# Two-layer conditioned transformer trunk with attention, state-space mixing and gated feed-forward

A Trainium2 kernel in Tile, and a series of changes to it. Each change is traced through the code, then its result is given.

The kernel keeps the residual x in SBUF and runs two layers of feed-forward, mixer and feed-forward; activations and weights are split into high and low F32R parts that `mm3` multiplies. Normalisation sums squares with a matmul against `self.rf`, refines a reciprocal root on the Vector engine and spreads it with a second matmul into `rb`. The mixer follows the step string `PROG`, which interleaves projections (`t`), attention (`S`, `T`, `V`), the state-space path (`u`, `U`, `s`, `o`, `b`, `g`) and output partial sums (`e`). Most activation tiles share 39 slots of tag "s", while PSUM results use tags "mm" and "ms". PE instructions keep code order under `manual_schedule`; the other engines are scheduled, with semaphores generated from each tile's recorded reads and writes.

## The inputs

The reference program's inputs, by name, type and shape:

~~~text
x: float32 [1, 256, 1024]
c: float32 [1, 1024]
ctx: float32 [1, 256, 1024]
c_ctx: float32 [1024]
w_ada: float32 [2, 1024, 9216]
b_ada: float32 [2, 9216]
norm_pre: float32 [2, 3, 1024]
norm_post: float32 [2, 3, 1024]
ffn_w_gate: float32 [2, 2, 1024, 2816]
ffn_w_up: float32 [2, 2, 1024, 2816]
ffn_w_down: float32 [2, 2, 2816, 1024]
w_in: float32 [2, 1024, 1792]
w_out: float32 [2, 1024, 1024]
attn_sink: float32 [2, 8]
ssm_lambda_re: float32 [2, 2, 16, 64]
ssm_lambda_im: float32 [2, 2, 16, 64]
ssm_log_step: float32 [2, 2, 16]
ssm_b_re: float32 [2, 2, 16, 64, 16]
ssm_b_im: float32 [2, 2, 16, 64, 16]
ssm_c_re: float32 [2, 2, 16, 16, 64]
ssm_c_im: float32 [2, 2, 16, 16, 64]
ssm_d: float32 [2, 256]
ssm_w_glu: float32 [2, 256, 256]
ssm_b_glu: float32 [2, 256]
conv_w: float32 [2, 3, 256]
~~~

## The kernel

This version passes the check below. Parts that the changes do not touch are left out, as marked.

~~~python
import math
from contextlib import ExitStack, contextmanager
import concourse.bass as bass
import concourse.tile as tile
from concourse import mybir
from concourse._compat import with_exitstack
F32 = mybir.dt.float32
F32R = mybir.dt.float32r
BF16 = mybir.dt.bfloat16
I32 = mybir.dt.int32
AF = mybir.ActivationFunctionType
OP = mybir.AluOpType
AX = mybir.AxisListType
PSUM = bass.MemoryType.PSUM
ENG = mybir.EngineType
NOSYNC = mybir.DependencyInfo(mybir.DependencyClass.NoSync, mybir.DependencyReason.DATA)
DRAM = bass.MemoryType.DRAM
D = 1024
KD = 8
NF = 22
NL = 2
SEQ = 256
CTX = 256
T = 512
EPS = 1e-6
SCALE = 64 ** -0.5
CH = 8
FGROUPS = (tuple(range(0, 5)), tuple(range(5, 10)), tuple(range(10, 15)), tuple(range(15, 22)))
RF = -27.0 / 1024
MAGIC_ROUND = 12582912.0
RAW = 4
WB = 6
FIRST = 3
SKEW_IN = 4
SLOTS = 39
ORDERED = (ENG.DVE, ENG.Activation, ENG.Pool, ENG.SP)
PO = (0, 1)
PI = (0, 1)
IP = ((), ())
KPAIRS = ((4, 5), (0, 1), (2, 6), (7, 3))
LP = (0, 1)
LT = 4
QSPLIT = (True, False)
PROG = (
    "q1 t10 u t10 U v t8 s0 t12 t8 t9 q0 q3 t11 k t12 s1 S2 w2 t9 t13 t11 t13 o0 S0 S5 T2 b0 q2 o1 V2 T5 w1 S1 b1 "
    "T0 w0 V5 S8 V0 T1 S11 e000 e050 e040 S3 T8 e210 e250 e100 e150 e140 V1 e110 e010 V8 w3 g S4 T11 e220 e120 e260 "
    "e060 e020 e340 e320 e160 e360 e270 e070 e170 w4 T3 V11 w5 T4 e370 e350 e300 e200 e130 e030 y10 e400 e240 y00 "
    "e330 S6 e310 e440 e470 e430 e410 e420 e450 V3 y30 e460 S7 e230 e550 y20 e500 T6 w7 e570 w6 e510 y40 e630 e660 "
    "e750 e540 e520 S10 e720 e740 e650 T7 e560 e760 e770 e700 S9 V6 e640 e730 e620 V4 e741 e610 e600 e771 e711 T9 "
    "e710 e670 e530 e611 y50 e751 V7 T10 e721 e361 y60 e621 e541 e701 y70 e651 e761 x0 z W1 V10 V9 e551 e601 e671 z "
    "e571 e631 e521 e731 e511 e561 e461 e661 e371 e641 e421 e201 y61 e241 W0 e341 e411 e531 e441 e301 e221 e431 "
    "e401 e451 e311 e471 e501 e331 z e131 e321 e121 e351 e251 e271 y71 e231 e261 e001 e211 y41 y51 z e161 e011 e151 "
    "e101 y31 e171 y21 e111 e141 y11 e021 e051 e071 e031 e041 e061 y01 x1",
    "t10 t8 S0 u t10 U S1 s0 r r t9 r r t8 r t12 v t12 t9 T0 S3 s1 S2 t11 T1 t11 V0 t13 t13 r r S4 r o0 S5 T2 S6 V1 "
    "o1 b0 r T4 V2 T3 V4 r b1 T5 S7 V5 r V3 T6 e001 e105 r e104 e011 e004 e100 r T7 e005 e002 e014 e101 e000 e012 g "
    "V7 r V6 e016 e006 e013 e017 e007 e015 e003 e107 e010 x0 e115 e102 e103 e114 e106 e112 e111 e117 e116 e113 e110 "
    "x1",
)
QP = ()
LPF = 4
TORD = (ENG.Activation, ENG.DVE)
UD = ((1, 0),)
UP = (1, 3, 5, 7)
KORD = (0, 4, 1, 5, 2, 6, 3, 7)
DTA = (5.1, 7.0, 6.64)
YB = (2.2, 2.9, 12.6)
YP = (45.0, 8.0, 4.12, 5.43, 8.37, 8.88, 12.75)
YS = ((6.42, 1.34, 4.28, 18.82, 6.31, 3.09, 0.29, 3.43, 7.65), (6.0, 2.0, 4.0, 16.0, 16.0, 4.0, 2.0, 4.0, 8.0))
YA = (1.0, 5.0, 0.1)
ND = 3
NDL = 2
FD = 1
class Trunk:
    def __init__(self, ctx, tc, a, out):
        self.tc, self.nc, self.a, self.out = tc, tc.nc, a, out
        self.n = 0
        self.streams = []
        self.pause = False
        P = lambda name, bufs, **k: ctx.enter_context(tc.tile_pool(name=name, bufs=bufs, **k))
        self.const = P("const", 1)
# ... lines 81 to 85 left out
        self.dram = P("dram", 1, space=DRAM)
    def nm(self, s):
        self.n += 1
        return f"{s}_{self.n}"
    def slot(self, s="s", dt=F32, shape=(128, 512)):
        return self.slots.tile(list(shape), dt, name=self.nm(s), tag="s")
    def ps(self, s="p"):
        return self.mm.tile([128, 512], F32, name=self.nm(s), tag="mm")
    def pm(self, s="m"):
        return self.ms.tile([128, 512], F32, name=self.nm(s), tag="ms")
    def cst(self, name, shape, dt=F32):
        return self.const.tile(list(shape), dt, name=name)
    def tiny(self, s, w, dt=F32):
        return self.small.tile([128, w], dt, name=self.nm(s), tag=f"t_{s}_{w}_{dt}")
    def carve(self, s, w, dt=F32):
        if not self.scratch:
            t = self.slot("scr")
            self.scratch = [t[:, i * w:(i + 1) * w] for i in range(512 // w)]
        t = self.scratch.pop()
        return t if dt == F32 else t.bitcast(dt)
    def wraw(self, src, cols=1024):
        w = self.wpool.tile([128, 1024], F32, name=self.nm("wr"), tag="wr", bufs=RAW)
        self.nc.sync.dma_start(w[:, :cols], src)
        return w
    def wsplit(self, src, cols=1024, pool=False):
        nc = self.nc
        w = self.wraw(src, cols)
        h = self.wpool.tile([128, 1024], F32R, name=self.nm("wh"), tag="wh")
        nc.scalar.activation(h[:, :cols], w[:, :cols], AF.Copy)
        lo = self.wpool.tile([128, 1024], F32R, name=self.nm("wl"), tag="wl")
        eng = nc.gpsimd if pool else nc.vector
        eng.tensor_tensor(lo[:, :cols], w[:, :cols], h.bitcast(F32)[:, :cols], op=OP.subtract)
        return h, lo
    def split(self, x, lo, hi, pool=False):
        nc = self.nc
        xh = self.slot("xh", F32R)
        nc.scalar.activation(xh[:, lo:hi], x[:, lo:hi], AF.Copy)
        xl = self.slot("xl", F32R)
        (nc.gpsimd if pool else nc.vector).tensor_tensor(xl[:, lo:hi], x[:, lo:hi], xh.bitcast(F32)[:, lo:hi], op=OP.subtract)
        return xh, xl
    def mm3(self, p, w, acts, lo, hi, ks=None, start=True, stop=True, o=None):
        nc = self.nc
        o = lo if o is None else o
# ... lines 129 to 131 left out
        for i, (xh, xl) in enumerate(acts):
# ... lines 133 to 139 left out
            self.tick(3 * (hi - lo) / 2370)
    def side(self, *gens, low=False):
        q = [list(gens), 0.0, 0.0, low]
        self.streams.append(q)
        return q
    def advance(self, q):
        while q[0]:
            try:
                q[2] = next(q[0][0])
                q[1] = 0.0
                return
            except StopIteration:
                q[0].pop(0)
        if q in self.streams:
            self.streams.remove(q)
    def tick(self, dt):
        for q in list(self.streams):
            if self.pause and q[3]:
                continue
            q[1] += dt
            if q[1] >= q[2]:
                self.advance(q)
    def drain(self, q):
        while q[0]:
            self.advance(q)
    def setup(self):
# ... lines 166 to 171 left out
        nc.gpsimd.dma_start(self.vec, a["vec"])
        nc.gpsimd.dma_start(self.bada, a["b_ada"])
        nc.scalar.dma_start(self.cv, a["cvecT"])
        nc.scalar.dma_start(self.ident, a["k_ident"])
        for d in range(0, KD, 2):
            nc.sync.dma_start(self.x[:, d:d + 2], a["xT"][:, d:d + 2])
# ... lines 178 to 183 left out
        self.rf = self.cst("rf", [128, 128])
        nc.vector.memset(self.rf, RF)
        self.identb = self.cst("identb", [128, 128], BF16)
        self.mod = [self.cst(f"mod{l}", [128, 9, KD, 2]) for l in range(NL)]
# ... lines 188 to 190 left out
    def setup2(self):
# ... lines 192 to 195 left out
        nc.sync.dma_start(tri, a["k_tri"])
        self.misc = self.cst("misc", [128, NL, 24])
        nc.sync.dma_start(self.misc, a["misc"])
        self.par = self.cst("par", [128, 3, NL * 16])
        nc.sync.dma_start(self.par, a["ssm_par"])
# ... lines 201 to 204 left out
        self.ij = self.cst("ij", [64, 128])
        nc.sync.dma_start(self.ij, a["k_ij"])
        self.trib = self.cst("trib", [128, 2, 128], BF16)
        nc.vector.tensor_copy(self.trib, tri)
        bg = self.misc[:, :, 16:18]
        nc.vector.tensor_scalar(bg, bg, 0.5, None, op0=OP.mult)
        sk = self.misc[:, :, :16]
        nc.vector.tensor_scalar(sk, sk, -1.0, None, op0=OP.mult)
    def conditioning(self):
        for s in range(2):
            self.nc.sync.dma_start(self.sb[:, s], self.a["cvec"][s:s + 1, :].to_broadcast([128, D]))
            self.nc.scalar.activation(self.sb[:, s], self.sb[:, s], AF.Silu)
    def ada_dot(self, w, l, m, b, s):
        self.nc.vector.scalar_tensor_tensor(self.junk, w, 1.0, self.sb[:, s], op0=OP.mult, op1=OP.mult,
                                            accum_out=self.mod[l][:, m, b, s:s + 1])
    def ada_end(self, l, m, bs, src=None):
        nc = self.nc
        n = bs.stop - bs.start
        s_ = m // 3
        mod = self.mod[l][:, m, bs]
        col = lambda x: x[:, bs, None].to_broadcast([128, n, 2])
        o = self.gs[l][s_][:, bs] if m % 3 == 1 else mod
        mod = mod if src is None else src
# ... lines 228 to 234 left out
        if m % 3 == 2:
            f = (1.0 if s_ == 1 else 0.5) * (RF if l == NL - 1 and s_ else 1.0)
            nc.vector.scalar_tensor_tensor(self.pv[l][s_][:, bs], mod, f,
                                           col(self.vec[:, l, 3 + s_]), op0=OP.mult, op1=OP.mult)
    def ada(self, l, m, dt):
        first = 1 if l == NL - 1 and m >= 5 else 0
        if first:
            self.nc.gpsimd.memset(self.mod[l][:, m], 0.0)
        for b in range(KD):
            w = self.wraw(self.a["w_ada"][l, m, b])
            for s in range(first, 2):
                self.ada_dot(w, l, m, b, s)
            yield dt
        self.ada_end(l, m, slice(0, KD))
        yield 0.1
    def rstd_bcast(self, parts, lo, hi):
        nc = self.nc
        nb = (hi - lo) // 128
        p = parts if not isinstance(parts, tuple) else self.colsum(None, parts[0], lo, hi, True, False)
        if isinstance(parts, tuple):
            self.colsum(p, parts[1], lo, hi, False, True)
        v = self.tiny("v", 4)[:, :nb]
        nc.vector.tensor_scalar(v, p[:, :nb], 1.0 / (D * RF), EPS, op0=OP.mult, op1=OP.add)
        ri = self.tiny("ri", 4, I32)[:, :nb]
        i = p[:, 128:128 + nb].bitcast(I32)
        nc.vector.tensor_scalar(i, v.bitcast(I32), 1, None, op0=OP.logical_shift_right)
        nc.vector.tensor_scalar(ri, i, -1.0, float(0x5F3759DF), op0=OP.mult, op1=OP.add)
        r = ri.bitcast(F32)
        cols = [slice(b, b + 1) for b in range(nb)]
        for step in range(2):
            t, r2 = self.tiny("t", 4), p[:, 132:136] if step else self.tiny("r", 4)
            if nb > 2:
                t, r2 = t[:, :nb], r2[:, :nb]
                nc.vector.tensor_tensor(t, r, r, op=OP.mult)
                nc.vector.tensor_tensor(t, t, v, op=OP.mult)
                if step == 0:
                    q = self.tiny("rd", 4)[:, :nb]
                    nc.vector.scalar_tensor_tensor(q, t, -10.0 / 3, t, op0=OP.add, op1=OP.mult)
                nc.vector.scalar_tensor_tensor(r2, q if step == 0 else t, -64.0 / 3 if step else 5.0, r, op0=OP.add,
                                               op1=OP.mult)
                r = r2
                continue
            for c in cols:
                nc.vector.tensor_scalar(t[:, c], r[:, c], v[:, c], r[:, c], op0=OP.mult, op1=OP.mult)
            if step == 0:
                q = self.tiny("rd", 4)
                for c in cols:
                    nc.vector.tensor_scalar(q[:, c], t[:, c], -10.0 / 3, t[:, c], op0=OP.add, op1=OP.mult)
                t = q
            for c in cols:
                nc.vector.tensor_scalar(r2[:, c], t[:, c], -64.0 / 3 if step else 5.0, r[:, c], op0=OP.add, op1=OP.mult)
            r = r2
        dg = self.slot("dg")
        nc.vector.tensor_tensor(dg.rearrange("p (b c) -> p b c", c=128)[:, :nb],
                                self.ident[:, None, :].to_broadcast([128, nb, 128]),
                                r[:, :nb, None].to_broadcast([128, nb, 128]), op=OP.mult)
        yield YB[1]
        rb = self.pm("rb")
        for c in range(0, hi - lo, 256):
            nc.tensor.matmul(rb[:, c:c + 256], self.rf, dg[:, c:c + 256], start=True, stop=True)
        return rb, (p[:, :256], p[:, 256:], rb[:, 256:])
    def colsum(self, p, t, lo, hi, first, last):
        p = p or self.pm("ss")
        for b in range((hi - lo) // 128):
            self.nc.tensor.matmul(p[:, b:b + 1], t[:, lo + b * 128:lo + (b + 1) * 128], self.rf[:, 0:1],
                                  start=first and b == 0, stop=last, skip_group_check=True)
        return p
    def square_acc(self, acc, src, n, lo, hi, last, sq):
        nc = self.nc
        if n == 0:
            nc.scalar.activation(acc[:, lo:hi], src[:, lo:hi], AF.Square)
        elif n == KD - 1:
            nc.scalar.activation(last[:, lo:hi], src[:, lo:hi], AF.Square)
        else:
            nc.scalar.activation(sq, src[:, lo:hi], AF.Square)
            nc.vector.tensor_tensor(acc[:, lo:hi], acc[:, lo:hi], sq, op=OP.add)
    def pre(self, H, l, s_, span, parts):
# ... lines 312 to 317 left out
        with self.in_order(ENG.DVE, ENG.Activation):
            for d in range(KD + 1):
                if d < KD:
                    nc.vector.scalar_tensor_tensor(sc[d % 3], self.x[d][:, lo:hi], self.gs[l][s_][:, d, s:s + 1],
                                                   rb[:, :hi - lo], op0=OP.mult, op1=OP.mult)
                    nc.scalar.activation(H[d][0][:, lo:hi], sc[d % 3], AF.Identity, bias=bs[d])
                if d:
                    xh, xl = H[d - 1]
                    nc.vector.scalar_tensor_tensor(xl[:, lo:hi], sc[(d - 1) % 3], bs[d - 1], xh.bitcast(F32)[:, lo:hi],
                                                   op0=OP.add, op1=OP.subtract)
    def newH(self):
        return [(self.slot("hh", F32R), self.slot("hl", F32R)) for _ in range(KD)]
    def boundary(self, y, yparts, l, s_, span, nxt):
# ... lines 331 to 345 left out
        yield from self.pre(nxt[0], nxt[1], nxt[2], span, (acc, lastsq))
    def rstd_col(self, sm, o):
        v = self.nc.vector
        x, t, q = (self.tiny(s, 4)[:, :1] for s in ("v", "t", "rd"))
# ... lines 350 to 361 left out
    def rows(self):
        nc = self.nc
        l = NL - 1
        for i in range(2):
            p = self.pm("pr")
            nc.tensor.matmul(p[:KD, :128], self.pv[l][i + 1][:, :, 1], self.ident, start=True, stop=True)
            t = self.slots.tile([128, 512], F32, name=self.nm("bt"), tag="bt", bufs=2)[:KD, :128]
            nc.scalar.activation(t, p[:KD, :128], AF.Copy)
            dr = self.dram.tile([KD, 128], F32, name=self.nm("pvr"))
# ... lines 371 to 430 left out
    def mmr(self, p, act, w, t, o, start, stop):
        c = slice(CTX + t * 128, CTX + t * 128 + 128)
        (xh, xl), (wh, wl) = act, w
        mm = lambda x_, a_, st, sp: self.nc.tensor.matmul(p, x_[:, c], a_[:, o:o + 512], start=st, stop=sp,
                                                          skip_group_check=True)
        mm(xh, wh, start, False)
        mm(xl, wh, False, False)
        mm(xh, wl, False, stop)
    def ffn_last(self, U, pend):
# ... lines 440 to 443 left out
        def glu(f, p):
            G[f] = self.slot("xh", F32R), self.slot("xl", F32R)
            gh, gl = G[f]
            g = self.slot("g")[:, lo:]
            u = p[:, 256:]
            nc.scalar.activation(g, p[:, :256], AF.Silu)
            nc.vector.tensor_tensor(u, g, u, op=OP.mult)
            nc.scalar.activation(gh[:, lo:], u, AF.Copy)
            nc.vector.tensor_tensor(gl[:, lo:], u, gh.bitcast(F32)[:, lo:], op=OP.subtract)
        def weights(f):
            return [self.wsplit(a["wgu"][l, 1, i, f], pool=i in LP or f < LPF) for i in range(2)]
        def down(f, t, h):
            if not y:
                y.extend([self.ps("yr") for _ in range(2)] for _ in range(2))
            if f not in wd:
                wd[f] = self.wsplit(a["wdr"][f], pool=2 in LP)
            self.mmr(y[t][h], G[f], wd[f], t, h * 512, f == 0, f == NF - 1)
        W = []
        for f in range(2):
            for i, tag in enumerate(("wh", "wl")):
                w = self.wpool.tile([128, 1024], F32, name=self.nm("wf"), tag=tag)
# ... lines 465 to 480 left out
        H = self.newH()
# ... lines 482 to 503 left out
    def skewed(self, units, H, pend, done):
        W = {}
# ... lines 506 to 529 left out
    def ffn(self, l, j, H, pend, nxt, order=None):
# ... lines 531 to 534 left out
        for gi, fs in enumerate(FGROUPS):
            G = {}
            def glu(f, pg, pu, lo, hi, late=False):
                if f not in G:
                    G[f] = self.slot("xh", F32R), self.slot("xl", F32R)
                gh, gl = G[f]
                g = (self.own("tbb1") if late else self.slot("g"))[:, lo:hi]
                nc.scalar.activation(g, pg, AF.Silu)
                nc.vector.tensor_tensor(pu, g, pu, op=OP.mult)
                nc.scalar.activation(gh[:, lo:hi], pu, AF.Copy)
                nc.vector.tensor_tensor(gl[:, lo:hi], pu, gh.bitcast(F32)[:, lo:hi], op=OP.subtract)
            def weights(f, pool=True):
                return [self.wsplit(a["wgu"][l, j, i, f], pool=pool and i in PI) for i in range(2)]
            def gate_up(f, ws, lo, hi, late=False):
                ps = [self.ps("pgu") for _ in range(2)]
                for p, w in zip(ps, ws):
                    self.mm3(p, w, H, lo, hi)
                glu(f, ps[0][:, lo:hi], ps[1][:, lo:hi], lo, hi, late)
            rest = fs
            if gi == 0 and not isinstance(pend, list):
                rest = fs[FIRST:]
                new = lambda s: self.wpool.tile([128, 1024], F32R, name=self.nm(s), tag=s)
# ... lines 557 to 582 left out
            def evac(d, lo, hi, c=0):
                if gi == 0:
                    nc.scalar.activation(y[d][:, lo:hi], pd[d][:, lo:hi], AF.Copy)
                else:
                    nc.vector.tensor_tensor(y[d][:, lo:hi], y[d][:, lo:hi], pd[d][:, lo:hi], op=OP.add)
                if lastg:
                    self.square_acc(yacc, y[d], c, lo, hi, ysq, pd[d][:, lo:hi])
            def down(d):
                return self.wsplit(a["wd"][2 * l + j, d, :, fs[0] * 128:(fs[-1] + 1) * 128], n * 128,
                                   pool=lastg and d % 2 in PO)
            def downs(ds, lo, hi):
                for ks in (range(n - 1), range(n - 1, n)):
                    for d in ds:
                        if not ks.start:
                            if d not in wd:
                                wd[d] = down(d)
                            pd[d] = self.ps("pd")
                        self.mm3(pd[d], wd[d], acts[ks.start:ks.stop], lo, hi, ks, ks.start == 0, ks.stop == n)
# ... lines 601 to 629 left out
    def own(self, tag, bufs=1):
        return self.slots.tile([128, 512], F32, name=self.nm(tag), tag=tag, bufs=bufs)
# ... lines 632 to 654 left out
    def ssm_params(self):
# ... lines 656 to 679 left out
        pw = self.wpool.tile([128, 1024], F32, name=self.nm("pw"), tag="wr", bufs=RAW)[:, :2 * 9 * w]
# ... lines 681 to 722 left out
        self.pw = [self.dram.tile([128, 512], F32, name=self.nm("pw")) for _ in range(2)]
# ... lines 724 to 742 left out
        def like(x):
            if len(x.shape) == 3:
                return x.rearrange("p (a b) -> p a b", a=orr.shape[1])
            return x
# ... lines 747 to 753 left out
    def ssm_tables(self, l):
        nc, a, g = self.nc, self.a, self.nc.gpsimd
        dr = lambda s, n=1024: self.dram.tile([128, n], F32, name=self.nm(s))
# ... lines 757 to 803 left out
        zd = self.dram.tile([256, 240], F32, name=self.nm("Z"))
        for gq in range(4):
            gs = slice(4 * gq, 4 * gq + 4)
            ws = slice(4 * gq, 4 * gq + 4)
            VV = []
# ... lines 809 to 893 left out
    def ssm_chunks1(self, u):
        nc = self.nc
        ut = []
        for half in range(2):
            t = self.wpool.tile([128, 1024], F32, name=self.nm("ut"), tag="wr", bufs=RAW)
# ... lines 899 to 911 left out
    def ssm_chunks2(self, ut):
        nc = self.nc
        U = []
        for gq in range(4):
# ... lines 916 to 923 left out
            else:
                nc.scalar.activation(x, p, AF.Copy)
            U += [x[:, i * 128:(i + 1) * 128] for i in range(4)]
        return U
    def ssm_states(self, l, gh, U):
        nc = self.nc
        v = nc.vector
        E, pe = [], []
        for ri in range(2):
            w = self.wraw(self.W[l, gh, ri])
            p = self.ps("pe")
            for i in range(8):
                for d in range(2):
                    hf = slice(64 * d, 64 * d + 64)
                    nc.tensor.matmul(p[hf, i * 64:(i + 1) * 64], w[:, i * 128 + 64 * d:i * 128 + 64 * d + 64],
                                     U[8 * gh + i][:, 64 * d:64 * d + 64], start=True, stop=True,
                                     skip_group_check=True, tile_position=(0, 64 * d))
            e = self.own("tx", 2)
            nc.scalar.activation(e, p, AF.Copy)
            E.append(e)
            pe.append(p)
        R = []
        for i in range(3):
            r = self.own("tvv", 2) if i < 2 else self.own("tt")
            nc.sync.dma_start(r, self.R[l, gh, i])
            R.append(r)
        co, si, rho = R
        tt = [self.own("tw"), self.own("tz")]
        X = [self.own("tc"), self.own("tpw")]
        for i in range(2):
            nc.gpsimd.tensor_tensor(tt[i], E[1 - i], si, op=OP.mult)
        for i, o in enumerate((OP.add, OP.subtract)):
            v.tensor_tensor(pe[i], pe[i], co, op=OP.mult)
            v.tensor_tensor(X[i], pe[i], tt[i], op=o)
        Y = [self.own(f"tbb{i}") for i in range(2)]
        for i in range(2):
            v.tensor_tensor_scan(Y[i], rho, X[i], 0.0, op0=OP.mult, op1=OP.add)
        S = [self.slot("S") for _ in range(2)]
        z = lambda x: x.rearrange("p (g c) -> p g c", c=64)
        f, r = slice(0, 64), slice(64, 128)
        for i, o, tags in ((1, OP.add, ("tw", "tz")), (0, OP.subtract, ("tc", "tpw"))):
            tt = [self.own(t) for t in tags]
            nc.gpsimd.tensor_tensor(tt[1], Y[1 - i], si, op=OP.mult)
            v.tensor_tensor(tt[0], Y[i], co, op=OP.mult)
            s, t0, t1 = z(S[i]), z(tt[0]), z(tt[1])
            v.memset(s[f, :, 0:1], 0.0)
            v.memset(s[r, :, 31:32], 0.0)
            v.tensor_tensor(s[f, :, 1:64], t0[f, :, 0:63], t1[f, :, 0:63], op=o)
            v.tensor_tensor(s[r, :, 30::-1], t0[r, :, 0:31], t1[r, :, 0:31], op=o)
            v.tensor_tensor(s[r, :, 63:31:-1], t0[r, :, 31:63], t1[r, :, 31:63], op=o)
        return S
    def ssm_out(self, l, gh, U, S, lo):
# ... lines 976 to 980 left out
        yt = self.wpool.tile([128, 1024], F32, name=self.nm("yt"), tag="wr", bufs=RAW)
# ... lines 982 to 992 left out
        pv = p[:, :128 * r].rearrange("p (g j h) -> p g j h", g=r, j=CH)
        nc.scalar.activation(o[:, :r // 2], pv[:, :r // 2], AF.Copy)
        nc.vector.tensor_copy(o[:, r // 2:], pv[:, r // 2:])
        return yt
    def ssm_back(self, yt, lo):
        nc = self.nc
        cl = lo // CH
        n = 64 - cl
        p = self.ps("pyt")
        pv = p.rearrange("p (c j) -> p c j", j=CH)
        for j in range(CH):
            for q in range(128 // n):
                c = slice(n * q, n * q + n)
                nc.tensor.matmul(pv[c, cl:, j], yt[c, j * n:j * n + n], self.ident[c, c], start=True, stop=True,
                                 skip_group_check=True, tile_position=(n * q, n * q))
        g = self.slot("gelu")[:, lo:]
        x = p[:, lo:]
        nc.scalar.activation(g, x, AF.Square, scale=math.sqrt(0.044715))
        nc.vector.scalar_tensor_tensor(g, g, 1.0, x, op0=OP.add, op1=OP.mult)
        nc.scalar.activation(g, g, AF.Tanh, scale=math.sqrt(2.0 / math.pi))
        nc.vector.scalar_tensor_tensor(g, g, 1.0, x, op0=OP.add, op1=OP.mult)
        return g
    def ssm_glu(self, l, G, cat, lo):
        nc = self.nc
        wg = self.slot("wglu")
        nc.sync.dma_start(wg, self.a["w_glu"][l])
        for half in range(2):
            p = self.ps("pglu")
            for k in range(2):
                nc.tensor.matmul(p[:, lo:], wg[:, k * 256 + half * 128:k * 256 + half * 128 + 128], G[k],
                                 start=k == 0, stop=k == 1)
            o = p[:, lo:]
            nc.scalar.activation(o, o, AF.Tanh, bias=self.misc[:, l, 16 + half:17 + half], scale=0.25)
            nc.vector.scalar_tensor_tensor(o, o, 1.0, G[half], op0=OP.add, op1=OP.mult)
            ch, cl = self.slot("xh", F32R), self.slot("xl", F32R)
            nc.scalar.activation(ch[:, lo:], o, AF.Copy, scale=0.25)
            nc.vector.scalar_tensor_tensor(cl[:, lo:], o, 0.25, ch.bitcast(F32)[:, lo:], op0=OP.mult, op1=OP.subtract)
            cat[6 + half] = ch, cl
    def attn_s(self, l, i, q, k, qt):
        nc = self.nc
        S = [self.ps("S") for _ in range(2)]
        for part in ((qt,) if qt is not None else (0, 1)):
            for ab in range(2):
                pr = slice(64 * ab, 64 * ab + 64)
                if qt is not None:
                    o, qo = S[ab], CTX + qt * 128
                else:
                    o, qo = S[ab][:, part * 256:part * 256 + 256], part * 128
                xy = ((0, 0), (1, 0), (0, 1)) if len(q) > 1 else ((0, 0),)
                for n, (x, y) in enumerate(xy):
                    nc.tensor.matmul(o, q[x][pr, qo:qo + 128], k[y][pr, :o.shape[1]], start=n == 0,
                                     stop=qt is None and n == len(xy) - 1, skip_group_check=True, tile_position=(64 * ab, 0))
        if qt is not None:
            c = 384 if qt == 0 else 256
            for ab in range(2):
                nc.tensor.matmul(S[ab][:, c:c + 128], self.identb, self.trib[:, qt], start=False, stop=True,
                                 skip_group_check=True)
        n = 1 if qt is not None else 2
        w = 512 // n
        mx = self.tiny("mx", 4)
        for ab in range(2):
            nc.vector.tensor_reduce(mx[:, n * ab:n * ab + n], S[ab].rearrange("p (n k) -> p n k", n=n), axis=AX.X,
                                    op=OP.max)
        sink = self.misc[:, l, 4 * i:4 * i + 2 * n] if n == 2 else self.misc[:, l, 4 * i:4 + 4 * i:2]
        cols = [slice(j, j + 1) for j in range(2 * n)]
        nm, es, sm = (self.tiny(t, 4) for t in ("nm", "es", "sm"))
        for c in cols:
            nc.vector.tensor_scalar(nm[:, c], mx[:, c], -SCALE, sink[:, c], op0=OP.mult, op1=OP.min)
        for c in cols:
            nc.vector.tensor_scalar(es[:, c], nm[:, c], sink[:, c], None, op0=OP.subtract)
        Pm = [self.slot("P") for _ in range(2)]
        part = lambda j: Pm[j // n][:, j % n * w:j % n * w + w]
        for j in range(2 * n):
            nc.scalar.activation(part(j), S[j // n][:, j % n * w:j % n * w + w], AF.Exp, bias=nm[:, j:j + 1],
                                 scale=SCALE, accum_out=sm[:, j:j + 1])
        nc.scalar.activation(es[:, :2 * n], es[:, :2 * n], AF.Exp)
        for c in cols:
            nc.vector.tensor_scalar(sm[:, c], sm[:, c], es[:, c], None, op0=OP.add)
        rd = self.tiny("rd", 4)[:, :2 * n]
        nc.vector.reciprocal(rd, sm[:, :2 * n])
        for j in range(2 * n):
            nc.scalar.activation(part(j), part(j), AF.Copy, scale=rd[:, j:j + 1])
        return Pm
    def attn_t(self, Pm, qt):
        nc = self.nc
        PT = []
        for ab in range(2):
            pt = self.pm("pt")
            for j in range(4):
                o = j if qt is not None else 2 * (j % 2) + j // 2
                nc.tensor.transpose(pt[:, o * 128:(o + 1) * 128], Pm[ab][:, j * 128:(j + 1) * 128], self.ident)
            t = self.slot("PT")
            if ab:
                nc.vector.tensor_copy(t, pt)
            else:
                nc.scalar.activation(t, pt, AF.Copy)
            PT.append(t)
        return PT
    def attn_pv(self, PT, vt, cat, i, qt):
        nc = self.nc
        O = self.ps("O")
        nk, w = (4, 128) if qt is not None else (2, 256)
        for kt in range(nk):
            for ab in range(2):
                pr = slice(64 * ab, 64 * ab + 64)
                nc.tensor.matmul(O[pr, :w], vt[:, kt * 128 + 64 * ab:kt * 128 + 64 * ab + 64],
                                 PT[ab][:, kt * w:(kt + 1) * w], start=kt == 0, stop=kt == nk - 1,
                                 skip_group_check=True, tile_position=(0, 64 * ab))
        ch, cl = cat[i]
        o = 0 if qt is None else CTX + qt * 128
        nc.scalar.activation(ch[:, o:o + w], O[:, :w], AF.Copy)
        nc.vector.tensor_tensor(cl[:, o:o + w], O[:, :w], ch.bitcast(F32)[:, o:o + w], op=OP.subtract)
    def mixer(self, l, H, pend, newH):
        nc, a = self.nc, self.a
        last = l == NL - 1
        both = self.spans
        lo = CTX if last else 0
        ev, cat = {}, {}
        def evac(t, p, lo, hi=T):
            if t not in ev:
                ev[t] = self.slot("wi")
            nc.scalar.activation(ev[t][:, lo:hi], p, AF.Copy)
        def rope(t):
            s = ev[t]
            sw = self.slot("sw")
            mask = [(i + 16) % 32 for i in range(32)]
            nc.vector.stream_shuffle(sw[:, 256:], s[:, 256:], mask)
            nc.gpsimd.tensor_tensor(sw[:, 256:], sw[:, 256:], self.ropec[:, 1], op=OP.mult)
            nc.gpsimd.tensor_tensor(s[:, 256:], s[:, 256:], self.ropec[:, 0], op=OP.mult)
            nc.gpsimd.tensor_tensor(s[:, 256:], s[:, 256:], sw[:, 256:], op=OP.add)
        pi = {}
        def tile_in(t):
            if t not in pi:
                pi[t] = self.ps("pw"), self.wsplit(a["w_in"][l, t], pool=t in IP[last])
                self.mm3(pi[t][0], pi[t][1], H[:4], lo, T, range(4), True, False)
                return
            p, w = pi.pop(t)
            self.mm3(p, w, H[4:], lo, T, range(4, 8), False, True)
            evac(t, p[:, lo:], lo)
            if t >= 12:
                conv(t - 12)
# ... lines 1134 to 1148 left out
        def done(n, p, span):
            for h in range(2):
                t = 2 * n + h
                evac(t, p[:, h * 256:h * 256 + 256], span[0], span[1])
                if span[2] == 1 and (t == 2 or t >= 4):
                    rope(t)
# ... lines 1155 to 1157 left out
        def vtok():
            pv = self.pm("pvt")
            for tt in range(4):
                nc.tensor.transpose(pv[:, tt * 128:(tt + 1) * 128], ev[3][:, tt * 128:(tt + 1) * 128], self.ident)
            nc.scalar.activation(vt, pv, AF.Copy)
# ... lines 1163 to 1169 left out
        def weight(d):
            wo[d] = self.wsplit(a["w_out"][l, d], pool=True)
        def part(d, k, s):
            lo, hi, _ = both[s]
            p, done = po.setdefault((d, s), ([], []))
            if not p:
                p.append(self.ps("po"))
            self.mm3(p[0], wo[d], [cat[k]], lo, hi, [k], not done, len(done) == KD - 1)
            done.append(k)
        def oevac(d, s):
            lo, hi, _ = both[s]
            p = po.pop((d, s))[0][0][:, lo:hi]
            nc.scalar.activation(y[d][:, lo:hi], p, AF.Copy)
            self.square_acc(yacc, y[d], len(ny[s]), lo, hi, ysq, p)
            ny[s].append(d)
        def bound(s):
            if not out:
                H2.extend(newH())
            g = self.boundary(y, (yacc, ysq), l, 1, both[s], (H2, l, 2))
            out.append((both[s], self.side(g) if s else [[g], 0.0, 0.0, False]))
            self.advance(out[s][1])
        qs, ks = {}, []
        def qsplit(i):
            qs[i] = self.split(ev[4 + i], lo, T, pool=i in QP)
        def ksplit():
            ks.extend(self.split(ev[2], 0, T))
        wr, yr, us, q = {}, {}, [], []
        def rows_out(t, h, k):
            i = [k in z for z in KPAIRS].index(True)
            if (h, i) not in wr:
                wr[h, i] = self.wsplit(a["w_outr"][h, i], pool=True)
            p, done = yr.setdefault((t, h), ([], []))
            if not p:
                p.append(self.ps("yr"))
            self.mmr(p[0], cat[k], wr[h, i], t, KPAIRS[i].index(k) * 512, not done, len(done) == KD - 1)
            done.append(k)
        def halves():
            return [us[d // 2][:, d % 2 * 256:d % 2 * 256 + 256] for d in range(KD)]
        def tail(t):
            if not us:
                us.extend(self.slot("u") for _ in range(KD // 2))
            q.append(self.tail(t, [yr[t, h][0][0] for h in range(2)], 0, halves()))
            for _ in range(2 - t):
                next(q[t])
        rows = self.rows() if last else None
        units = [(i, qt) for i in range(4) for qt in ((0, 1) if last else (0, 1, None))]
        P, PT = {}, {}
        def attn_s(n):
            i, qt = units[n]
            if not QSPLIT[last]:
                qs[i] = ev[4 + i],
            P[n] = self.attn_s(l, i, qs[i], ks if QSPLIT[last] else (ev[2],), qt)
        def early_out(n):
            if last:
                rows_out(n // 100, n // 10 % 10, n % 10)
            else:
                part(n // 100, n // 10 % 10, n % 10)
        steps = dict(
            t=tile_in, u=lambda n: ut.extend(self.ssm_chunks1(u)), U=lambda n: U.extend(self.ssm_chunks2(ut)),
            v=lambda n: vtok(), k=lambda n: ksplit(), q=qsplit,
            s=lambda n: S.append(self.ssm_states(l, n, U)), o=lambda n: yt.append(self.ssm_out(l, n, U, S[n], lo)),
            b=lambda n: G.append(self.ssm_back(yt[n], lo)), w=weight, r=lambda n: next(rows, None),
            g=lambda n: self.ssm_glu(l, G, cat, lo), e=early_out, x=tail if last else bound, S=attn_s,
            y=lambda n: oevac(n // 10, n % 10), z=lambda n: self.advance(out[0][1]), W=weight,
            T=lambda n: PT.update({n: self.attn_t(P.pop(n), units[n][1])}),
            V=lambda n: self.attn_pv(PT.pop(n), vt, cat, *units[n]))
        for step in PROG[last].split():
            steps[step[0]](int(step[1:] or 0))
        return (halves(), q) if last else (H2, out)
    @contextmanager
    def in_order(self, *engines):
        ins = self.nc.cur_bb.bb.instructions
        last = ins[-1]
        yield
        prev = {}
        for i in ins[next(k for k in reversed(range(len(ins))) if ins[k] is last) + 1:]:
            if i.engine in engines:
                if i.engine in prev:
                    self.tc.add_manual_dep(i, prev[i.engine], NOSYNC, reason="in_order")
                prev[i.engine] = i.name
    def first(self, H, ws):
        nc, a = self.nc, self.a
        g0, sh = self.gs[0][0], self.mod[0]
        cs = self.slot("cvp")
        nc.gpsimd.memset(cs[:, :256], 0.0)
        cv = cs[:, :256].rearrange("p (k s) -> p k s", k=KD)
        sel = cs[:, 256:258]
# ... lines 1257 to 1259 left out
        def row(d, *ms):
            if d not in rows:
                rows[d] = self.ps("ad") if d < 2 else self.pm("ad")
            for m in ms or range(2):
                w = self.wraw(a["w_ada0"][d, m])
                for k in range(KD):
                    g = slice(k % 4 * 32, k % 4 * 32 + 32)
                    nc.tensor.matmul(rows[d][g, m * 128:m * 128 + 128], cv[:, k], w[:, k * 128:k * 128 + 128],
                                     start=k < 4, stop=k >= 4, skip_group_check=True, tile_position=(0, k % 4 * 32))
        acc = self.slot("xacc")
        for d in range(KD):
            sq = self.slot("xq") if d else acc
            nc.scalar.activation(sq, self.x[d], AF.Square)
            if d:
                nc.vector.tensor_tensor(acc, acc, sq, op=OP.add)
# ... lines 1275 to 1278 left out
        def copy(d):
            t = self.own("tx", 2)[:, :256]
            nc.scalar.activation(t, rows[d][:, :256], AF.Copy)
            rows[d] = rows[d], t
        def weights(lo, hi):
            for (h, l_), src in ws:
                w = self.slot("wr0")[:, :hi - lo]
                nc.sync.dma_start(w, src[:, lo:hi])
                nc.scalar.activation(h[:, lo:hi], w, AF.Copy)
                nc.gpsimd.tensor_tensor(l_[:, lo:hi], w, h.bitcast(F32)[:, lo:hi], op=OP.subtract)
        def norm(d):
            xn[d] = self.own(("tw", "tz", "tc")[d % 3])
            for lo, hi in ((0, CTX), (CTX, T)) if d == 0 else ((0, T),):
                nc.vector.tensor_tensor(xn[d][:, lo:hi], self.x[d][:, lo:hi], rb[:, lo:hi], op=OP.mult)
        def sums(d):
            p, t = rows.pop(d)
            o = p[:, None, 256:260]
            for m in range(2):
                nc.tensor.matmul(o[:, 0, 2 * m:2 * m + 2], t[:, m * 128:m * 128 + 128], sel, start=True, stop=True,
                                 skip_group_check=True)
            for m in (1, 0):
                self.ada_end(0, m, slice(d, d + 1), o[:, :, 2 * m:2 * m + 2])
        def out(d):
            xh, xl = H[d]
            h = self.slot("h32")
            for lo, hi, s in self.spans:
                g, b = g0[:, d, s:s + 1], sh[:, 0, d, s:s + 1]
                nc.scalar.activation(xh[:, lo:hi], xn[d][:, lo:hi], AF.Identity, bias=b, scale=g)
                nc.vector.tensor_scalar(h[:, lo:hi], xn[d][:, lo:hi], g, b, op0=OP.mult, op1=OP.add)
            nc.vector.tensor_tensor(xl, h, xh.bitcast(F32), op=OP.subtract)
# ... lines 1309 to 1341 left out
    def run(self):
        self.setup()
        H = self.newH()
# ... lines 1345 to 1366 left out
def trunk_kernel(ctx: ExitStack, tc: tile.TileContext, a, out):
    ctx.enter_context(tc.manual_schedule(engines={mybir.EngineType.PE}))
    Trunk(ctx, tc, a, out).run()
def _pack(i):
# ... lines 1371 to 1414 left out
    o["k_mask16"] = f(np.tile(np.eye(32, 16, dtype=np.float32), (4, 1)))
# ... lines 1416 to 1431 left out
def build(arrays):
    import concourse.bacc as _bacc
    nc = _bacc.Bacc("TRN2", target_bir_lowering=False, num_devices=1)
    a = {k: nc.dram_tensor(f"in_{k}_dram", v.shape, mybir.dt.from_np(v.dtype), kind="ExternalInput").ap()
         for k, v in arrays.items()}
    out = nc.dram_tensor("out_0_dram", (2, 128, D), F32, kind="ExternalOutput").ap()
    with tile.TileContext(nc, schedule_with_timeline_sim=True) as tc:
        trunk_kernel(tc, a, out)
    return nc
def kernel(**inputs):
    import numpy as _np
    from concourse.bass_utils import run_bass_kernel_spmd as _run
    arrays = _pack(inputs)
    nc = build(arrays)
    r = _run(nc, [{f"in_{k}_dram": v for k, v in arrays.items()}], core_ids=[0])
    got = r.results[0]["out_0_dram"]
    return _np.ascontiguousarray(_np.asarray(got).reshape(1, SEQ, D))
~~~

## The check

Each version is built for the chip and then run in the instruction-level simulator with its race detector on. The run must end, and the outputs must be finite and agree with the reference within bounds. A version can fail by a data race (a PSUM bank conflict among them), a semaphore race, a deadlock, NaN or inf, wrong values, a read of memory that it has not written, or a refusal by the build. The simulator fills memory that was never written with NaN and refuses most reads of bytes that still belong to an earlier tile. Tile gives a tile its slot at its first write; tiles of one tag take their slots in the order in which the code first writes them, while other ready work may be reordered; a deadlock over slots is found when the kernel is built.

## Change 1, to the kernel above

~~~diff
--- before.py
+++ after.py
@@ -950,21 +950,19 @@
         co, si, rho = R
         tt = [self.own("tw"), self.own("tz")]
         X = [self.own("tc"), self.own("tpw")]
-        for i in range(2):
-            nc.gpsimd.tensor_tensor(tt[i], E[1 - i], si, op=OP.mult)
-        for i, o in enumerate((OP.add, OP.subtract)):
-            v.tensor_tensor(pe[i], pe[i], co, op=OP.mult)
-            v.tensor_tensor(X[i], pe[i], tt[i], op=o)
+        for i, (s0, s1, o) in enumerate(((0, 1, OP.add), (1, 0, OP.subtract))):
+            v.tensor_tensor(tt[0], E[s0], co, op=OP.mult)
+            nc.gpsimd.tensor_tensor(tt[1], E[s1], si, op=OP.mult)
+            v.tensor_tensor(X[i], tt[0], tt[1], op=o)
         Y = [self.own(f"tbb{i}") for i in range(2)]
         for i in range(2):
             v.tensor_tensor_scan(Y[i], rho, X[i], 0.0, op0=OP.mult, op1=OP.add)
         S = [self.slot("S") for _ in range(2)]
         z = lambda x: x.rearrange("p (g c) -> p g c", c=64)
         f, r = slice(0, 64), slice(64, 128)
-        for i, o, tags in ((1, OP.add, ("tw", "tz")), (0, OP.subtract, ("tc", "tpw"))):
-            tt = [self.own(t) for t in tags]
-            nc.gpsimd.tensor_tensor(tt[1], Y[1 - i], si, op=OP.mult)
-            v.tensor_tensor(tt[0], Y[i], co, op=OP.mult)
+        for i, (s0, s1, o) in enumerate(((0, 1, OP.subtract), (1, 0, OP.add))):
+            v.tensor_tensor(tt[0], Y[s0], co, op=OP.mult)
+            nc.gpsimd.tensor_tensor(tt[1], Y[s1], si, op=OP.mult)
             s, t0, t1 = z(S[i]), z(tt[0]), z(tt[1])
             v.memset(s[f, :, 0:1], 0.0)
             v.memset(s[r, :, 31:32], 0.0)
~~~

This change rewrites the rotations in ssm_states to multiply the SBUF copies E instead of pe and to use one tt pair for all four rounds. Two things are to be checked: whether X and S keep their operand pairing and sign under the new (s0, s1, o) tuples, and whether each reuse of tt[0] and tt[1] waits for the earlier round's reads.

`E[i]` is a Copy of the PSUM tile that `pe[i]` names, so it holds the same fp32 numbers. Tuple `(0, 1, OP.add)` forms E[0]·co + E[1]·si, and `(1, 0, OP.subtract)` forms E[1]·co − E[0]·si: the old X[0] and X[1]. After the scans, `(0, 1, OP.subtract)` gives S[0] = Y[0]·co − Y[1]·si, and `(1, 0, OP.add)` gives S[1] = Y[1]·co + Y[0]·si. The old loop made the same two, S[1] first. The gpsimd operands all lie in SBUF, which the Trainium skill's page "PSUM — Partial Sum Buffer" demands of that engine.

`tt` is one "tw" and one "tz" tile, written in four rounds. Gpsimd rewrites tt[1] three times; the vector reads before those rewrites are the X[0] add, the X[1] subtract and the three `s[...]` combinations of S[0]. All fall on one tile's access history, so each rewrite gets a write-after-read wait, and each vector read waits for the write. tt[0] is tracked alike on vector alone. In this function "tc" and "tpw" now serve only X, and each call takes one tile of every single-buffer tag.

Verdict: it passes the check.

Result: the version passed the check.

## Change 2, to the kernel above

~~~diff
--- before.py
+++ after.py
@@ -208,8 +208,6 @@
         nc.vector.tensor_copy(self.trib, tri)
         bg = self.misc[:, :, 16:18]
         nc.vector.tensor_scalar(bg, bg, 0.5, None, op0=OP.mult)
-        sk = self.misc[:, :, :16]
-        nc.vector.tensor_scalar(sk, sk, -1.0, None, op0=OP.mult)
     def conditioning(self):
         for s in range(2):
             self.nc.sync.dma_start(self.sb[:, s], self.a["cvec"][s:s + 1, :].to_broadcast([128, D]))
@@ -254,7 +252,7 @@
         if isinstance(parts, tuple):
             self.colsum(p, parts[1], lo, hi, False, True)
         v = self.tiny("v", 4)[:, :nb]
-        nc.vector.tensor_scalar(v, p[:, :nb], 1.0 / (D * RF), EPS, op0=OP.mult, op1=OP.add)
+        nc.vector.tensor_scalar(v, p[:, :nb], 1.0 / D, EPS, op0=OP.mult, op1=OP.add)
         ri = self.tiny("ri", 4, I32)[:, :nb]
         i = p[:, 128:128 + nb].bitcast(I32)
         nc.vector.tensor_scalar(i, v.bitcast(I32), 1, None, op0=OP.logical_shift_right)
~~~

This change removes the negation of the first sixteen misc columns in setup2 and drops RF from the factor that forms v in rstd_bcast. Two things are to be checked: whether attn_s reads sink with the sign that its min and subtract expect, and whether v equals the mean square plus EPS given the value in the self.rf column that colsum multiplies by.

`attn_s` forms `nm` as the minimum of −SCALE·mx and the `sink` column, then `es` as nm minus that column. With −s in the column for a sink logit s, nm is −max(SCALE·mx, s) and the exponent is s + nm. The removed lines supplied that minus sign. With +s the exponent is nm − s, so the sink enters inverted.

`self.rf` is memset to RF = -27/1024, and `colsum` multiplies by `self.rf[:, 0:1]`, so p holds RF times the sum of squares. Dividing by D alone leaves v = RF·ms + EPS. For ms = 1 that is about −0.0264, bits near 0xBCD80000. The logical shift works on raw bits (the Trainium skill, "DVE: scalar operands, raw-bit mode, write accounting and state across instructions") and yields 0x5E6C0000; the seed comes near 0x00CB59DF, about 1.9e-38.

r·r underflows, the steps scale r by 5 and −64/3, and rb is about 5e-38 where 1 is due. This fault is met first: `pre` fills H from rb, and the mixer's projections read H before any sink is used.

Verdict: it gives wrong values.

Result: the version gave wrong values.

~~~text
output 0 (1, 256, 1024): relative error 1.113e+00 (under 2e-2 is asked for); farthest at (0, 15, 265): 4.781798362731934 for -19.3481502532959
~~~

## Change 3, to the kernel above

~~~diff
--- before.py
+++ after.py
@@ -262,7 +262,7 @@
         r = ri.bitcast(F32)
         cols = [slice(b, b + 1) for b in range(nb)]
         for step in range(2):
-            t, r2 = self.tiny("t", 4), p[:, 132:136] if step else self.tiny("r", 4)
+            t, r2 = self.tiny("t", 4), self.tiny("r", 4)
             if nb > 2:
                 t, r2 = t[:, :nb], r2[:, :nb]
                 nc.vector.tensor_tensor(t, r, r, op=OP.mult)
@@ -285,9 +285,9 @@
                 nc.vector.tensor_scalar(r2[:, c], t[:, c], -64.0 / 3 if step else 5.0, r[:, c], op0=OP.add, op1=OP.mult)
             r = r2
         dg = self.slot("dg")
-        nc.vector.tensor_tensor(dg.rearrange("p (b c) -> p b c", c=128)[:, :nb],
-                                self.ident[:, None, :].to_broadcast([128, nb, 128]),
-                                r[:, :nb, None].to_broadcast([128, nb, 128]), op=OP.mult)
+        for b in range(nb):
+            nc.vector.tensor_scalar(dg[:, b * 128:(b + 1) * 128], self.ident, r[:, b:b + 1], RF, op0=OP.mult,
+                                    op1=OP.mult)
         yield YB[1]
         rb = self.pm("rb")
         for c in range(0, hi - lo, 256):
~~~

This change makes both Newton steps in rstd_bcast write a tiny "r" tile and builds dg block by block with tensor_scalar, multiplying by r and RF. Two things are to be checked: whether the step constants, the RF in dg and the RF in self.rf together leave rb equal to the reciprocal root, and whether the "r" tag has slots for both steps' tiles at once.

The seed r is close to 1/√v, so t = r·r·v is close to 1. Step 0 multiplies r by t² − (10/3)t + 5 = 8/3. Step 1 then sees t = 64/9 and multiplies by 64/9 − 64/3 = −128/9. The two factors give −1024/27, which is 1/RF, so r leaves the loop as 1/(RF·√v). The new `dg` line stores ident·r·RF, that is 1/√v on each diagonal. `nc.tensor.matmul(rb[:, c:c + 256], self.rf, dg[:, c:c + 256], start=True, stop=True)` contracts dg with a tile memset to RF, as the Trainium skill's "TensorE: Matmul & The Clock Gate" defines lhsT.T @ rhs. RF is thus applied twice and rb = RF/√v, about −0.0264/√v.

In step 1 the last vector operation reads step 0's "r" tile while writing its own, so two tiles of the tag are live where the second used to lie in `p[:, 132:136]`. The pool's slot count stands in a line left out; with at least two slots, no operand of the arithmetic above changes. `pre` multiplies `self.x` by rb, so normalised activations arrive with the wrong sign and about 1/38 of their size.

Verdict: it gives wrong values.

Result: the version gave wrong values.

~~~text
output 0 (1, 256, 1024): relative error 1.124e+00 (under 2e-2 is asked for); farthest at (0, 44, 95): 7.701563835144043 for -19.78827476501465
~~~

## Change 4, to the kernel above

This one passes the check and is taken as given; a later change starts from it.

~~~diff
--- before.py
+++ after.py
@@ -42,8 +42,8 @@
 LT = 4
 QSPLIT = (True, False)
 PROG = (
-    "q1 t10 u t10 U v t8 s0 t12 t8 t9 q0 q3 t11 k t12 s1 S2 w2 t9 t13 t11 t13 o0 S0 S5 T2 b0 q2 o1 V2 T5 w1 S1 b1 "
-    "T0 w0 V5 S8 V0 T1 S11 e000 e050 e040 S3 T8 e210 e250 e100 e150 e140 V1 e110 e010 V8 w3 g S4 T11 e220 e120 e260 "
+    "q0 t10 k u t10 U q1 S2 v t8 s0 t12 T2 S5 t8 t9 V2 q3 t12 T5 S0 s1 t9 w2 t11 V5 T0 t13 t11 V0 t13 o0 q2 S1 b0 "
+    "o1 w1 S8 b1 w0 T1 S11 e000 e050 e040 S3 T8 e210 e250 e100 e150 e140 V1 e110 e010 V8 w3 g S4 T11 e220 e120 e260 "
     "e060 e020 e340 e320 e160 e360 e270 e070 e170 w4 T3 V11 w5 T4 e370 e350 e300 e200 e130 e030 y10 e400 e240 y00 "
     "e330 S6 e310 e440 e470 e430 e410 e420 e450 V3 y30 e460 S7 e230 e550 y20 e500 T6 w7 e570 w6 e510 y40 e630 e660 "
     "e750 e540 e520 S10 e720 e740 e650 T7 e560 e760 e770 e700 S9 V6 e640 e730 e620 V4 e741 e610 e600 e771 e711 T9 "
@@ -56,6 +56,7 @@
     "V7 r V6 e016 e006 e013 e017 e007 e015 e003 e107 e010 x0 e115 e102 e103 e114 e106 e112 e111 e117 e116 e113 e110 "
     "x1",
 )
+EARLY = ((2, 5, 0), ())
 QP = ()
 LPF = 4
 TORD = (ENG.Activation, ENG.DVE)
@@ -1028,7 +1029,7 @@
             nc.scalar.activation(ch[:, lo:], o, AF.Copy, scale=0.25)
             nc.vector.scalar_tensor_tensor(cl[:, lo:], o, 0.25, ch.bitcast(F32)[:, lo:], op0=OP.mult, op1=OP.subtract)
             cat[6 + half] = ch, cl
-    def attn_s(self, l, i, q, k, qt):
+    def attn_s(self, l, i, q, k, qt, early=False):
         nc = self.nc
         S = [self.ps("S") for _ in range(2)]
         for part in ((qt,) if qt is not None else (0, 1)):
@@ -1060,7 +1061,7 @@
             nc.vector.tensor_scalar(nm[:, c], mx[:, c], -SCALE, sink[:, c], op0=OP.mult, op1=OP.min)
         for c in cols:
             nc.vector.tensor_scalar(es[:, c], nm[:, c], sink[:, c], None, op0=OP.subtract)
-        Pm = [self.slot("P") for _ in range(2)]
+        Pm = [self.own("bt", 2) if early else self.slot("P") for _ in range(2)]
         part = lambda j: Pm[j // n][:, j % n * w:j % n * w + w]
         for j in range(2 * n):
             nc.scalar.activation(part(j), S[j // n][:, j % n * w:j % n * w + w], AF.Exp, bias=nm[:, j:j + 1],
@@ -1073,7 +1074,7 @@
         for j in range(2 * n):
             nc.scalar.activation(part(j), part(j), AF.Copy, scale=rd[:, j:j + 1])
         return Pm
-    def attn_t(self, Pm, qt):
+    def attn_t(self, Pm, qt, early=False):
         nc = self.nc
         PT = []
         for ab in range(2):
@@ -1081,7 +1082,7 @@
             for j in range(4):
                 o = j if qt is not None else 2 * (j % 2) + j // 2
                 nc.tensor.transpose(pt[:, o * 128:(o + 1) * 128], Pm[ab][:, j * 128:(j + 1) * 128], self.ident)
-            t = self.slot("PT")
+            t = self.own("tws", 2) if early else self.slot("PT")
             if ab:
                 nc.vector.tensor_copy(t, pt)
             else:
@@ -1218,7 +1219,8 @@
             i, qt = units[n]
             if not QSPLIT[last]:
                 qs[i] = ev[4 + i],
-            P[n] = self.attn_s(l, i, qs[i], ks if QSPLIT[last] else (ev[2],), qt)
+            P[n] = self.attn_s(l, i, qs[i], ks if QSPLIT[last] else (ev[2],), qt,
+                               n in EARLY[last])
         def early_out(n):
             if last:
                 rows_out(n // 100, n // 10 % 10, n % 10)
@@ -1231,7 +1233,7 @@
             b=lambda n: G.append(self.ssm_back(yt[n], lo)), w=weight, r=lambda n: next(rows, None),
             g=lambda n: self.ssm_glu(l, G, cat, lo), e=early_out, x=tail if last else bound, S=attn_s,
             y=lambda n: oevac(n // 10, n % 10), z=lambda n: self.advance(out[0][1]), W=weight,
-            T=lambda n: PT.update({n: self.attn_t(P.pop(n), units[n][1])}),
+            T=lambda n: PT.update({n: self.attn_t(P.pop(n), units[n][1], n in EARLY[last])}),
             V=lambda n: self.attn_pv(PT.pop(n), vt, cat, *units[n]))
         for step in PROG[last].split():
             steps[step[0]](int(step[1:] or 0))
~~~

## Change 5, on top of change 4

~~~diff
--- before.py
+++ after.py
@@ -951,21 +951,19 @@
         co, si, rho = R
         tt = [self.own("tw"), self.own("tz")]
         X = [self.own("tc"), self.own("tpw")]
-        for i in range(2):
-            nc.gpsimd.tensor_tensor(tt[i], E[1 - i], si, op=OP.mult)
-        for i, o in enumerate((OP.add, OP.subtract)):
-            v.tensor_tensor(pe[i], pe[i], co, op=OP.mult)
-            v.tensor_tensor(X[i], pe[i], tt[i], op=o)
+        for i, (s0, s1, o) in enumerate(((0, 1, OP.add), (1, 0, OP.subtract))):
+            v.tensor_tensor(tt[0], E[s0], co, op=OP.mult)
+            nc.gpsimd.tensor_tensor(tt[1], E[s1], si, op=OP.mult)
+            v.tensor_tensor(X[i], tt[0], tt[1], op=o)
         Y = [self.own(f"tbb{i}") for i in range(2)]
         for i in range(2):
             v.tensor_tensor_scan(Y[i], rho, X[i], 0.0, op0=OP.mult, op1=OP.add)
         S = [self.slot("S") for _ in range(2)]
         z = lambda x: x.rearrange("p (g c) -> p g c", c=64)
         f, r = slice(0, 64), slice(64, 128)
-        for i, o, tags in ((1, OP.add, ("tw", "tz")), (0, OP.subtract, ("tc", "tpw"))):
-            tt = [self.own(t) for t in tags]
-            nc.gpsimd.tensor_tensor(tt[1], Y[1 - i], si, op=OP.mult)
-            v.tensor_tensor(tt[0], Y[i], co, op=OP.mult)
+        for i, (s0, s1, o) in enumerate(((0, 1, OP.subtract), (1, 0, OP.add))):
+            v.tensor_tensor(tt[0], Y[s0], co, op=OP.mult)
+            nc.gpsimd.tensor_tensor(tt[1], Y[s1], si, op=OP.mult)
             s, t0, t1 = z(S[i]), z(tt[0]), z(tt[1])
             v.memset(s[f, :, 0:1], 0.0)
             v.memset(s[r, :, 31:32], 0.0)
@@ -1008,8 +1006,9 @@
                                  skip_group_check=True, tile_position=(n * q, n * q))
         g = self.slot("gelu")[:, lo:]
         x = p[:, lo:]
-        nc.scalar.activation(g, x, AF.Square, scale=math.sqrt(0.044715))
-        nc.vector.scalar_tensor_tensor(g, g, 1.0, x, op0=OP.add, op1=OP.mult)
+        nc.scalar.activation(g, x, AF.Square)
+        nc.vector.tensor_scalar(g, g, 0.044715, 1.0, op0=OP.mult, op1=OP.add)
+        nc.vector.tensor_tensor(g, g, x, op=OP.mult)
         nc.scalar.activation(g, g, AF.Tanh, scale=math.sqrt(2.0 / math.pi))
         nc.vector.scalar_tensor_tensor(g, g, 1.0, x, op0=OP.add, op1=OP.mult)
         return g
~~~

This change computes the ssm_states rotations from E with one reused tt pair and splits the gelu polynomial in ssm_back into a plain Square, a tensor_scalar and a multiply. Two things are to be checked: whether X and S keep their pairing and signs while tt is overwritten between rounds, and whether g holds x times one plus 0.044715 x squared before the Tanh.

E[0] and E[1] are Copy results in SBUF. Round one puts E[0]·co in tt[0] and E[1]·si in tt[1] and adds them into X[0]; round two puts E[1]·co and E[0]·si there and subtracts into X[1]. Rounds three and four yield S[0] = Y[0]·co − Y[1]·si and S[1] = Y[1]·co + Y[0]·si, the combinations of the version it starts from. tt[1] is written by gpsimd and read by vector. Before its three rewrites stand the X[0] add, the X[1] subtract and three shifted subtracts over `t1`; the tile's access history turns each into a wait, and tt[0] is tracked in the same way on vector.

In `ssm_back`, Square leaves x² in g, `tensor_scalar` makes it 0.044715·x² + 1, and the multiply makes x·(1 + 0.044715·x²). The former Square with scale √0.044715, plus one, times x, is the same polynomial. These lines only read x, at most one PSUM input per instruction, and each in-place write covers the range it reads. Read-after-write edges on g order Square, both vector operations and Tanh.

Verdict: it passes the check.

Result: the version passed the check.

## Change 6, to the kernel above

~~~diff
--- before.py
+++ after.py
@@ -1007,8 +1007,9 @@
                                  skip_group_check=True, tile_position=(n * q, n * q))
         g = self.slot("gelu")[:, lo:]
         x = p[:, lo:]
-        nc.scalar.activation(g, x, AF.Square, scale=math.sqrt(0.044715))
-        nc.vector.scalar_tensor_tensor(g, g, 1.0, x, op0=OP.add, op1=OP.mult)
+        nc.scalar.activation(g, x, AF.Square)
+        nc.vector.tensor_scalar(g, g, 0.044715, 1.0, op0=OP.mult, op1=OP.add)
+        nc.vector.tensor_tensor(g, g, x, op=OP.mult)
         nc.scalar.activation(g, g, AF.Tanh, scale=math.sqrt(2.0 / math.pi))
         nc.vector.scalar_tensor_tensor(g, g, 1.0, x, op0=OP.add, op1=OP.mult)
         return g
@@ -1021,8 +1022,8 @@
             for k in range(2):
                 nc.tensor.matmul(p[:, lo:], wg[:, k * 256 + half * 128:k * 256 + half * 128 + 128], G[k],
                                  start=k == 0, stop=k == 1)
-            o = p[:, lo:]
-            nc.scalar.activation(o, o, AF.Tanh, bias=self.misc[:, l, 16 + half:17 + half], scale=0.25)
+            o = self.slot("sg")[:, lo:]
+            nc.scalar.activation(o, p[:, lo:], AF.Tanh, bias=self.misc[:, l, 16 + half:17 + half], scale=0.25)
             nc.vector.scalar_tensor_tensor(o, o, 1.0, G[half], op0=OP.add, op1=OP.mult)
             ch, cl = self.slot("xh", F32R), self.slot("xl", F32R)
             nc.scalar.activation(ch[:, lo:], o, AF.Copy, scale=0.25)
@@ -1054,24 +1055,30 @@
             nc.vector.tensor_reduce(mx[:, n * ab:n * ab + n], S[ab].rearrange("p (n k) -> p n k", n=n), axis=AX.X,
                                     op=OP.max)
         sink = self.misc[:, l, 4 * i:4 * i + 2 * n] if n == 2 else self.misc[:, l, 4 * i:4 + 4 * i:2]
-        cols = [slice(j, j + 1) for j in range(2 * n)]
-        nm, es, sm = (self.tiny(t, 4) for t in ("nm", "es", "sm"))
-        for c in cols:
-            nc.vector.tensor_scalar(nm[:, c], mx[:, c], -SCALE, sink[:, c], op0=OP.mult, op1=OP.min)
-        for c in cols:
-            nc.vector.tensor_scalar(es[:, c], nm[:, c], sink[:, c], None, op0=OP.subtract)
-        Pm = [self.slot("P") for _ in range(2)]
-        part = lambda j: Pm[j // n][:, j % n * w:j % n * w + w]
-        for j in range(2 * n):
-            nc.scalar.activation(part(j), S[j // n][:, j % n * w:j % n * w + w], AF.Exp, bias=nm[:, j:j + 1],
-                                 scale=SCALE, accum_out=sm[:, j:j + 1])
-        nc.scalar.activation(es[:, :2 * n], es[:, :2 * n], AF.Exp)
-        for c in cols:
-            nc.vector.tensor_scalar(sm[:, c], sm[:, c], es[:, c], None, op0=OP.add)
+        m = self.tiny("m", 4)[:, :2 * n]
+        nc.vector.scalar_tensor_tensor(m, mx[:, :2 * n], SCALE, sink, op0=OP.mult, op1=OP.max)
+        nm = self.tiny("nm", 4)[:, :2 * n]
+        nc.vector.tensor_scalar(nm, m, -1.0, None, op0=OP.mult)
+        es = self.tiny("es", 4)[:, :2 * n]
+        nc.vector.tensor_tensor(es, sink, m, op=OP.subtract)
+        nc.scalar.activation(es, es, AF.Exp)
+        sm = self.tiny("sm", 4)[:, :2 * n]
+        Pm = []
+        for ab in range(2):
+            P = self.slot("P")
+            for z in range(n):
+                j = ab * n + z
+                nc.scalar.activation(P[:, z * w:(z + 1) * w], S[ab][:, z * w:(z + 1) * w], AF.Exp, bias=nm[:, j:j + 1],
+                                     scale=SCALE, accum_out=sm[:, j:j + 1])
+            Pm.append(P)
+        nc.vector.tensor_tensor(sm, sm, es, op=OP.add)
         rd = self.tiny("rd", 4)[:, :2 * n]
-        nc.vector.reciprocal(rd, sm[:, :2 * n])
-        for j in range(2 * n):
-            nc.scalar.activation(part(j), part(j), AF.Copy, scale=rd[:, j:j + 1])
+        nc.vector.reciprocal(rd, sm)
+        for ab in range(2):
+            for z in range(n):
+                j = ab * n + z
+                o = Pm[ab][:, z * w:(z + 1) * w]
+                nc.vector.tensor_scalar(o, o, rd[:, j:j + 1], None, op0=OP.mult)
         return Pm
     def attn_t(self, Pm, qt):
         nc = self.nc
~~~

This change rewrites the gelu polynomial, moves the ssm_glu gate into an SBUF tile "sg", and recasts the attn_s softmax around a positive maximum m. Two things are to be checked: whether the sink columns of misc, as setup2 leaves them, have the sign that the max and the es subtraction need, and whether tag "s" has a free slot for each "sg" tile.

`setup2` multiplies `self.misc[:, :, :16]` by -1.0, so for a sink logit s the column read as `sink` holds −s. The removed lines were built on that: the minimum of −SCALE·mx and −s is −max(SCALE·mx, s), and subtracting −s gives the exponent s − max. The new lines take m = max(SCALE·mx, −s) and `es` = −s − m. Scores become exp(SCALE·S − m), and the term added to `sm` is exp(−s − m) where exp(s − m) belongs. The shift m cancels in the quotient, but e^−s in place of e^s does not. `rd` therefore divides by a wrong sum in every row whose s is not zero.

Each half of `ssm_glu` writes one "sg" tile and reads it in three instructions of that half. All `t` steps stand before `g` in both strings, so the 16 slots of H have lost their `tile_in` readers by then. The gelu lines still form x·(1 + 0.044715·x²). The misweighted P reaches `cat[i]` through `attn_t` and `attn_pv`, so the output carries wrong attention values.

Verdict: it gives wrong values.

Result: the version gave wrong values.

~~~text
output 0 (1, 256, 1024): relative error 1.152e-01 (under 2e-2 is asked for); farthest at (0, 5, 265): 10.616735458374023 for 6.647603988647461
~~~
